# A change to a kernel

A Trainium2 kernel in Tile. Each change is traced through the code before it is run; then its result is given, and at the end why.

## The inputs

From the reference program:

~~~python
D_MODEL = 1024
BATCH = 1
SEQ = 1024
DEPTH = 2
N_MIXERS = 2
N_A_LAYERS = (DEPTH + 1) // 2
N_B_LAYERS = DEPTH // 2
NORM_EPS = 1e-5
D_FF = 4 * D_MODEL
N_MOD = 6
S5_WIDTH = D_MODEL
S5_GROUP = 16
S5_GROUPS = S5_WIDTH // S5_GROUP
S5_STATE = 64
S5_CHUNK = 128
S5_DT_MIN = 0.001
S5_DT_MAX = 0.1
M2_D_INNER = 2 * D_MODEL
M2_HEADDIM = 64
M2_HEADS = M2_D_INNER // M2_HEADDIM
M2_GROUPS = 4
M2_HPG = M2_HEADS // M2_GROUPS
M2_STATE = 128
M2_CONV = 4
M2_CHUNK = 128
M2_CONV_DIM = M2_D_INNER + 2 * M2_GROUPS * M2_STATE
M2_IN_DIM = M2_D_INNER + M2_CONV_DIM + M2_HEADS
M2_DT_MIN = 0.001
M2_DT_MAX = 0.1
kernel_name = 'hybrid_s5_ssd_adaln_trunk'
~~~

The reference program's inputs, by name, type and shape:

~~~text
x: float32 [1, 1024, 1024]
c: float32 [1, 1024]
ada_w: float32 [2, 1024, 6144]
ada_b: float32 [2, 6144]
norm_mix_g: float32 [2, 1024]
norm_mlp_g: float32 [2, 1024]
mlp_w1: float32 [2, 1024, 4096]
mlp_w2: float32 [2, 4096, 1024]
s5_w_in: float32 [1, 1024, 1024]
s5_lambda_re: float32 [1, 64, 64]
s5_lambda_im: float32 [1, 64, 64]
s5_log_dt: float32 [1, 64]
s5_b_re: float32 [1, 64, 64, 16]
s5_b_im: float32 [1, 64, 64, 16]
s5_c_re: float32 [1, 64, 16, 64]
s5_c_im: float32 [1, 64, 16, 64]
s5_d: float32 [1, 1024]
s5_w_glu: float32 [1, 1024, 2048]
s5_b_glu: float32 [1, 2048]
m2_w_in: float32 [1, 1024, 5152]
m2_conv_w: float32 [1, 4, 3072]
m2_conv_b: float32 [1, 3072]
m2_dt_bias: float32 [1, 32]
m2_a_log: float32 [1, 32]
m2_d: float32 [1, 32]
m2_norm_g: float32 [1, 2048]
m2_w_out: float32 [1, 2048, 1024]
final_norm_g: float32 [1024]
~~~

## The kernel

This version passes the check below. Parts that the changes do not touch are left out, as marked.

~~~python
import math
import struct
from contextlib import ExitStack
from types import SimpleNamespace
import concourse.bass as bass
import concourse.tile as tile
from concourse import mybir
from concourse.masks import make_identity
from concourse._compat import with_exitstack
F32 = mybir.dt.float32
F32R = mybir.dt.float32r
I32 = mybir.dt.int32
AF = mybir.ActivationFunctionType
ALU = mybir.AluOpType
PSUM = bass.MemoryType.PSUM
DRAM = bass.MemoryType.DRAM
P = 128
D = 1024
L = 1024
HT = 512
KT = D // P
EARLY = 5
DOWN = "b11", "t3", "t2", "b22", "t1", "t4", "b21"
UPS = 14
EPS = 1e-5
MAGIC = 12582912.0
TWO_PI = 6.283185
C_ADAB = 0
C_GMIX = 96
C_GMLP = 112
C_GFIN = 128
C_BGLU = 136
C_CONVW = 152
C_CONVB = 248
C_D = 272
C_NG = 288
C_N = 304
def bits(v):
    return struct.unpack("I", struct.pack("f", v))[0]
def unbits(v):
    return struct.unpack("f", struct.pack("I", v))[0]
def half_of(half):
    return slice(half * HT, half * HT + HT)
def blk(i, n=P):
    return slice(i * n, i * n + n)
def psum(K):
    K.turn += 1
    i = K.turn % (6 if K.wide else 4)
    if i >= 4:
        return K.pw.tile([P, 512], F32, tag="pw", name="pd")
    return (K.ps if i < 2 or not K.psb else K.psb).tile([P, 512], F32, tag="ps", name="pd")
def psw(K):
    return K.pw.tile([P, 512], F32, tag="pw", name="pm")
def tmp(K, name):
    return K.tmp.tile([P, 512], F32, tag="t", bufs=6, name=name)
def split(K, hi, lo, src):
    K.nc.scalar.copy(hi, src)
    K.nc.vector.tensor_tensor(lo, src, hi.bitcast(F32), op=ALU.subtract)
def unit(K, src, n=1024):
    return unit_of(K, unit_raw(K, src, n), n)
def unit_raw(K, src, n=1024):
    raw = K.raw.tile([P, 1024], F32, tag="raw", name="raw")[:, 0:n]
    K.nc.sync.dma_start(raw, src)
    return raw
def unit_of(K, raw, n=1024):
    K.wturn = (K.wturn + 1) % len(K.wring)
    wt = K.wring[K.wturn]
    hi = wt.tile([P, 1024], F32R, tag="whi", name="whi")[:, 0:n]
    lo = wt.tile([P, 1024], F32R, tag="wlo", name="wlo")[:, 0:n]
    split(K, hi, lo, raw)
    return hi, lo
def unit_ring(K, *pools):
    K.wring, K.wturn = list(pools), -1
def mm3(K, ps, terms, start=True, stop=True, more=False):
    n = len(terms)
    for i, (wh, wl, xh, xl) in enumerate(terms):
        K.nc.tensor.matmul(ps, wh, xh, start=start and i == 0, stop=False, skip_group_check=more)
        K.nc.tensor.matmul(ps, wh, xl, start=False, stop=False, skip_group_check=more)
        K.nc.tensor.matmul(ps, wl, xh, start=False, stop=stop and i == n - 1, skip_group_check=more)
def project(K, u, h, half, p=None, ks=range(KT)):
    p = p or psum(K)
    wh, wl = u
    terms = [(wh[:, blk(k)], wl[:, blk(k)], *h[k][half]) for k in ks]
    mm3(K, p, terms, ks[0] == 0, ks[-1] == KT - 1)
    return p
def rsqrt(K, y, v):
    V = K.nc.vector
    n = v.shape[1]
    i = K.tmp.tile([P, n], I32, tag="rsi", name="rsi")
    t = K.tmp.tile([P, n], F32, tag="rst", name="rst")
    V.tensor_scalar(i, v.bitcast(I32), 1, None, op0=ALU.logical_shift_right)
# ... lines 92 to 95 left out
        V.tensor_tensor(t, t, v, op=ALU.mult)
        V.scalar_tensor_tensor(y, t, 1.5, yy, op0=ALU.add, op1=ALU.mult)
        yy = y
def pss(K):
    return K.pss.tile([P, 512], F32, tag="pss", name="pn")
def spread(K, y, bank=pss):
    pb = bank(K)
    for j in range(4):
        K.nc.tensor.matmul(pb[:, blk(j)], y[:, j:j + 1].to_broadcast([P, P]), K.ident, start=True, stop=True)
    return pb
def rstd_half(K, xs, bank=pss, between=lambda: None):
    nc = K.nc
    ss = tmp(K, "ss")
    for k, xa in enumerate(xs):
        if k == 0:
            nc.scalar.activation(ss, xa, AF.Square)
        else:
            sq = tmp(K, "sq")
            nc.scalar.activation(sq, xa, AF.Square)
            nc.vector.tensor_tensor(ss, ss, sq, op=ALU.add)
    pt = pss(K)
    for j in range(4):
        nc.tensor.matmul(pt[:, j:j + 1], ss[:, blk(j)], K.ones, start=True, stop=True)
    v = K.tmp.tile([P, 4], F32, tag="rsv", name="rsv")
    nc.vector.tensor_scalar(v, pt[:, 0:4], 1.0 / D, EPS, op0=ALU.mult, op1=ALU.add)
    y = K.tmp.tile([P, 4], F32, tag="rsy", name="rsy")
    rsqrt(K, y, v)
    between()
    return spread(K, y, bank)
def rstd_first(K, x):
    nc = K.nc
    pr = [psw(K), psw(K)]
    for k in range(KT):
        for f in range(2):
            sq = tmp(K, "sq")
            nc.scalar.activation(sq, x[k][f], AF.Square)
            nc.tensor.matmul(pr[f][0:1], K.ones, sq, start=k == 0, stop=k == KT - 1)
    pt = columns(K, pr, 8)
    v = K.tmp.tile([P, 8], F32, tag="rfv", name="rfv")
    nc.vector.tensor_scalar(v, pt[:, 0:8], 1.0 / D, EPS, op0=ALU.mult, op1=ALU.add)
    y = K.tmp.tile([P, 8], F32, tag="rfy", name="rfy")
    rsqrt(K, y, v)
    return [spread(K, y[:, f * 4:f * 4 + 4], psw) for f in range(2)]
def norm_steps(K, x, half, each, bank, order):
    nc = K.nc
    ss = K.br.tile([P, HT], F32, tag="ss", name="ss", bufs=1)
    for n, k in enumerate(order):
        if n == 0:
            nc.scalar.activation(ss, x[k][half], AF.Square)
        else:
            sq = tmp(K, "sq")
            nc.scalar.activation(sq, x[k][half], AF.Square)
            nc.vector.tensor_tensor(ss, ss, sq, op=ALU.add)
        yield
    yield
    pt = bank(K)
    for j in range(4):
        nc.tensor.matmul(pt[:, j:j + 1], ss[:, blk(j)], K.ones, start=True, stop=True)
    v = K.tmp.tile([P, 4], F32, tag="rsv", name="rsv")
    nc.vector.tensor_scalar(v, pt[:, 0:4], 1.0 / D, EPS, op0=ALU.mult, op1=ALU.add)
    y = K.tmp.tile([P, 4], F32, tag="rsy", name="rsy")
    rsqrt(K, y, v)
    for _ in range(4):
        yield
    pb = spread(K, y, bank)
    yield
    for k in order:
        each(k, pb)
        yield
def norm_tile(K, x, h, pb, G, sh):
    t = tmp(K, "nt")
    K.nc.vector.scalar_tensor_tensor(t, x, G, pb, op0=ALU.mult, op1=ALU.mult)
    shift_split(K, t, h, sh)
def shift_split(K, t, h, sh):
    hi, lo = h
    K.nc.scalar.activation(hi, t, AF.Identity, bias=sh)
    K.nc.vector.scalar_tensor_tensor(lo, t, sh, hi.bitcast(F32), op0=ALU.add, op1=ALU.subtract)
def h_tile(K, k, half, s, dtype=F32R):
    nm = f"h{k}{half}{'hl'[s]}"
    return K.hp.tile([P, HT], dtype, tag=nm, name=nm)
def h_half(K, h, half):
    for k in range(KT):
        h[k][half] = (h_tile(K, k, half, 0), h_tile(K, k, half, 1))
def h_new():
    return [[None, None] for _ in range(KT)]
def x_tiles(pool, order=range(KT)):
    x = h_new()
    for k in order:
        for f in range(2):
            x[k][f] = pool.tile([P, HT], F32, tag=f"x{k}{f}", name=f"x{k}{f}")
    return x
def x_load(K, x, src, ks=range(KT)):
    for k in ks:
        for f in range(2):
            K.nc.sync.dma_start(x[k][f], src[k, :, half_of(f)])
def together(main, other, ratio):
    for _ in main:
        for _ in range(ratio):
            next(other, None)
def drain(gen):
    for _ in gen:
        pass
def mod_rows(K, pool, c):
    nc = K.nc
    t = K.raw.tile([P, 1024], F32, tag="raw", name="craw")
    nc.sync.dma_start(t, c.to_broadcast([P, D]))
    K.cond = pool.tile([P, D], F32, name="cond")
    nc.scalar.activation(K.cond, t, AF.Tanh, scale=0.5)
    nc.vector.scalar_tensor_tensor(K.cond, K.cond, 1.0, t, op0=ALU.add, op1=ALU.mult)
def mod_setup(K):
    nc = K.nc
    cc, tc = K.tmp.tile([P, 8], F32, tag="cc", name="cc"), K.tmp.tile([P, 8], F32, tag="ct", name="ct")
    nc.scalar.dma_start(cc, K.io.ccol)
    nc.scalar.activation(tc, cc, AF.Tanh, scale=0.5)
    K.condc = K.const.tile([P, 8], F32, name="condc")
    nc.vector.scalar_tensor_tensor(K.condc, tc, 1.0, cc, op0=ALU.add, op1=ALU.mult)
    K.mod = K.const.tile([P, 96], F32, name="mod")
    K.G = K.const.tile([P, 32], F32, name="G")
def mod_block(K, ada, i, j):
    nc = K.nc
    o = i * 48 + j * 8
    acc = K.tmp.tile([P, 8], F32, tag="macc", name="macc")
    for k in range(8):
        mod_dot(K, ada[i, j * 8 + k], acc[:, k:k + 1])
        if k < 7:
            yield
    m = K.mod[:, o:o + 8]
    nc.vector.scalar_tensor_tensor(
        m, acc, 0.5, K.cst[:, C_ADAB + o:C_ADAB + o + 8], op0=ALU.mult, op1=ALU.add
    )
    if j in (1, 4):
        s = i * 2 + (j == 4)
        g0 = (C_GMLP if j == 4 else C_GMIX) + i * 8
        nc.vector.scalar_tensor_tensor(
            K.G[:, s * 8:s * 8 + 8], m, 1.0, K.cst[:, g0:g0 + 8], op0=ALU.add, op1=ALU.mult
        )
    yield
def mod_dot(K, w, acc):
    pool, bufs = (K.adap, K.nada) if K.adap else (K.raw, 4)
    r = pool.tile([P, 1024], F32, tag="ada" if K.adap else "raw", name="ada", bufs=bufs)
    K.nc.sync.dma_start(r, w)
    K.nc.vector.scalar_tensor_tensor(r, r, 1.0, K.cond, op0=ALU.mult, op1=ALU.mult, accum_out=acc)
def columns(K, rows, n):
    nc = K.nc
    row = K.wt.tile([P, 1024], F32, tag="whi", name="row")
    for f, r in enumerate(rows):
        nc.scalar.copy(row[0:1, half_of(f)], r[0:1])
    pt = pss(K)
    for j in range(n):
        nc.tensor.matmul(pt[:, j:j + 1], row[0:1, blk(j)], K.ones[0:1], start=True, stop=True)
    return pt
def mod_first(K):
    nc, V, io = K.nc, K.nc.vector, K.io
    def tile():
        return K.adap.tile([P, 1024], F32, tag="ada", name="ada", bufs=K.nada)
    blocks, rows = [], []
    for j in range(4):
        t = tile().rearrange("p (k c) -> p k c", k=2)
        nc.sync.dma_start(t, io.ada0[2 * j:2 * j + 2, :, 0:HT].rearrange("k p c -> p k c"))
        blocks.append(t)
    for i in list(range(4, 16)):
        t = tile()
        nc.sync.dma_start(t, io.ada[0, i])
        rows.append((i, t))
    pr = psum(K)
    for k in range(KT):
        nc.tensor.matmul(
            pr[0:1], K.condc[:, k:k + 1], blocks[k // 2][:, k % 2], start=k == 0, stop=k == KT - 1
        )
    pt = columns(K, [pr], 4)
    acc = K.tmp.tile([P, 16], F32, tag="mac0", name="mac0", bufs=1)
    for i, r in rows:
        V.scalar_tensor_tensor(r, r, 1.0, K.cond, op0=ALU.mult, op1=ALU.mult, accum_out=acc[:, i:i + 1])
    for n, (src, a, b) in enumerate(((pt, 0, 4), (acc, 4, 8), (acc, 8, 16))):
        V.scalar_tensor_tensor(
            K.mod[:, a:b], src[:, a:b], 0.5, K.cst[:, C_ADAB + a:C_ADAB + b], op0=ALU.mult, op1=ALU.add
        )
    V.scalar_tensor_tensor(
        K.G[:, 0:8], K.mod[:, 8:16], 1.0, K.cst[:, C_GMIX:C_GMIX + 8], op0=ALU.add, op1=ALU.mult
    )
def mod_gate(K, ada, k):
    V = K.nc.vector
    acc = K.tmp.tile([P, 1], F32, tag="mac1", name="mac1")
    mod_dot(K, ada[0, 16 + k], acc)
    m = K.mod[:, 16 + k:17 + k]
    V.scalar_tensor_tensor(m, acc, 0.5, K.cst[:, C_ADAB + 16 + k:C_ADAB + 17 + k], op0=ALU.mult, op1=ALU.add)
    V.tensor_scalar(K.g1h[:, k:k + 1], m, 0.5, None, op0=ALU.mult)
def mods(K, ada, i, js):
    for j in js:
        yield from mod_block(K, ada, i, j)
def modv(K, i, j):
    return K.mod[:, i * 48 + j * 8:i * 48 + j * 8 + 8]
def up_save(K, x, half, save):
    for k in range(KT):
        K.nc.gpsimd.dma_start(save[k, :, half_of(half)], x[k][half])
def up_first(K, x, G, sh, save):
    nc, V = K.nc, K.nc.vector
    h = h_new()
    h_half(K, h, 0)
    up_save(K, x, 0, save)
    pb = rstd_half(K, [x[k][0] for k in range(KT)])
    for k in range(KT):
        t, (hi, lo) = x[k][0], h[k][0]
        V.scalar_tensor_tensor(t, t, G[:, k:k + 1], pb, op0=ALU.mult, op1=ALU.mult)
        nc.scalar.activation(hi, t, AF.Identity, bias=sh[:, k:k + 1])
        V.scalar_tensor_tensor(lo, t, sh[:, k:k + 1], hi.bitcast(F32), op0=ALU.add, op1=ALU.subtract)
    return SimpleNamespace(b11=[h[k][0] for k in range(4)], b21=[h[4 + k][0] for k in range(4)])
def up_second(K, pan, pool, x, G, sh, save):
    nc, V = K.nc, K.nc.vector
    def panel(nm):
        return [
            tuple(pool.tile([P, HT], F32R, tag=f"{nm}{j}{s}", name=f"{nm}{j}{s}") for s in "hl") for j in range(4)
        ]
    pan.b22 = [(h_tile(K, 4 + j, 1, 0), h_tile(K, 4 + j, 1, 1)) for j in range(4)]
    pan.t1 = [(h_tile(K, j, 1, 0), h_tile(K, j, 1, 1)) for j in range(4)]
    pan.t4, pan.t3, pan.t2 = panel("t4"), panel("t3"), panel("t2")
    up_save(K, x, 1, save)
    dsh = K.tmp.tile([P, 4], F32, tag="dsh", name="dsh")
    V.tensor_tensor(dsh, sh[:, 4:8], sh[:, 0:4], op=ALU.subtract)
    pb = rstd_half(K, [x[k][1] for k in range(KT)])
    for _ in range(4):
        yield
    for j in range(4):
        t11, t12, t21, t22 = x[j][0], x[j][1], x[4 + j][0], x[4 + j][1]
        for k in (j, 4 + j):
            V.scalar_tensor_tensor(x[k][1], x[k][1], G[:, k:k + 1], pb, op0=ALU.mult, op1=ALU.mult)
        V.tensor_tensor(t11, t12, t11, op=ALU.subtract)
        t2 = tmp(K, "t2")
# ... lines 324 to 343 left out
def of_pair(m):
    i = m // 2 * 4 + m % 2
    return i, i + 2
class Up:
    def __init__(self, K, w1, bscr, sscr, cscr):
        self.K, self.w1, self.bscr, self.sscr, self.cscr = K, w1, bscr, sscr, cscr
    def bank(self, m):
        K = self.K
        return (K.ps if m % 4 < 2 else K.psb).tile([P, 512], F32, tag="ps", name="px")
    def second_bank(self):
        return self.K.pw.tile([P, 512], F32, tag="pw", name="pv")
    def product(self, p, u, o, panel, start):
        w = [a[:, o:o + HT] for a in u]
        mm3(self.K, p, [(w[0][:, blk(j)], w[1][:, blk(j)], *panel[j]) for j in range(4)], start, more=True)
    def held(self, p, name, to=None):
        t = tmp(self.K, name)
        if to is None:
            self.K.nc.scalar.copy(t, p)
        else:
            self.K.nc.vector.tensor_tensor(t, to, p, op=ALU.add)
        return t
    def act(self, t, p=None, on_act=False):
        nc = self.K.nc
        if p is not None:
            nc.vector.tensor_tensor(t, t, p, op=ALU.add)
        if on_act:
            nc.scalar.activation(t, t, AF.Relu)
            nc.scalar.activation(t, t, AF.Square)
        else:
            nc.vector.scalar_tensor_tensor(t, t, 0.0, t, op0=ALU.max, op1=ALU.mult)
        return t
    def put(self, nm, m, t):
        self.K.nc.gpsimd.dma_start(self.bscr[DOWN.index(nm)][m // 2][m % 2], t)
    def minus(self, nm, m, a, b, to=None):
        t = to if to is not None else self.K.to.tile([P, HT], F32, tag="tt", name="tt", bufs=4)
        self.K.nc.vector.tensor_tensor(t, a, b, op=ALU.subtract)
        self.put(nm, m, t)
        return t
    def early(self, m, pan):
        nc = self.K.nc
        u0 = unit(self.K, self.w1[of_pair(m)[0]])
        X, Z = self.bank(m), self.second_bank()
        self.product(X, u0, 0, pan.b11, True)
        s1 = self.held(X, "s1")
        nc.gpsimd.dma_start(self.sscr[m], s1)
        self.product(Z, u0, HT, pan.b21, True)
        nc.gpsimd.dma_start(self.cscr[m], self.act(self.held(Z, "s1z", s1), None, True))
    def sums(self, m, pool, late):
        K, V, g = self.K, self.K.nc.vector, SimpleNamespace(m=m)
        r0, r1 = g.raws = [unit_raw(K, self.w1[i]) for i in of_pair(m)]
        g.u0 = unit_of(K, r0) if late else None
        a22 = pool.tile([P, 1024], F32R, tag="br", name="a22", bufs=2)
        g.a22 = a22[:, 0:HT], a22[:, HT:]
        split(K, *g.a22, r1[:, HT:])
        V.tensor_tensor(r1[:, HT:], r1[:, 0:HT], r1[:, HT:], op=ALU.add)
        V.tensor_tensor(r1[:, 0:HT], r0[:, 0:HT], r1[:, 0:HT], op=ALU.subtract)
        V.tensor_tensor(r0[:, 0:HT], r1[:, HT:], r0[:, 0:HT], op=ALU.subtract)
        V.tensor_tensor(r0[:, HT:], r0[:, HT:], r0[:, 0:HT], op=ALU.subtract)
        return g
    def units(self, g):
        g.u1 = unit_of(self.K, g.raws[0])
        g.u2 = unit_of(self.K, g.raws[1])
    def begin(self, g, pan):
        K, m = self.K, g.m
# ... lines 408 to 423 left out
    def middle(self, g, pan):
        K, m = self.K, g.m
        if not g.u0:
            g.b12 = self.K.to.tile([P, HT], F32, tag="b12", name="b12", bufs=2)
            K.nc.sync.dma_start(g.b12, self.cscr[m])
        self.product(g.X, g.u2, HT, pan.t1, False)
        g.b21 = self.act(g.s7, g.X, not g.u0)
        self.put("b21", m, g.b21)
        self.product(g.W, g.a22, 0, pan.t4, False)
        g.b22 = self.act(g.s2, g.W, not g.u0)
        self.put("b22", m, g.b22)
        self.minus("t3", m, g.b22, g.b12)
    def last(self, g, pan):
        self.product(g.X, g.u1, HT, pan.b22, False)
    def finish(self, g):
        K, m = self.K, g.m
        if g.s is None:
            b11 = K.to.tile([P, HT], F32, tag="b12", name="r", bufs=2)
            K.nc.scalar.activation(b11, g.X, AF.Relu)
            self.act(b11)
        else:
            b11 = self.act(g.s, g.X, True)
        self.put("b11", m, b11)
        t1 = self.minus("t1", m, g.b12, b11, g.b12)
        t2 = self.minus("t2", m, g.b22, t1)
        self.minus("t4", m, g.b21, t2)
def mlp_down(K, pool, x, bscr, w2, gate, xscr, mid, extra):
    nc, V = K.nc, K.nc.vector
    held = [h_tile(K, p % 8, 0, p // 8, F32) for p in range(16)]
    A11, A12, A21, A22 = range(4)
    def block(s, a, i):
        return w2[s, i, :, a * 256:a * 256 + 256].rearrange("i p c -> p i c")
    def raw_w(q, s, after):
# ... lines 457 to 464 left out
        for a in ((A21,), (A22,), (A12,), (A21, A22), (A22,), (A12,))[q - 1]:
            t = K.raw.tile([P, 1024], F32, tag="raw", name="raw")
# ... lines 467 to 471 left out
    def raw_b(q, s):
        if q == 0:
            t = K.raw.tile([P, 1024], F32, tag="raw", name="br")
        else:
            t = (K.wz, pool)[s // 2 % 2].tile([P, 1024], F32, tag="br", name="br", bufs=2)
        t = t.rearrange("p (a t) -> p a t", a=2)
        nc.sync.dma_start(t, bscr[q][s].rearrange("a p t -> p a t"))
        return t
    def split_w(q, s, raw):
        wt = K.wring[(K.wturn + 1) % len(K.wring)]
# ... lines 482 to 486 left out
        K.wturn = (K.wturn + 1) % len(K.wring)
        hi = wt.tile([P, 1024], F32R, tag="whi", name="whi")
        lo = wt.tile([P, 1024], F32R, tag="wlo", name="wlo")
# ... lines 490 to 497 left out
    def split_w3(s, raw):
        for j in range(2):
            c = half_of(j)
            V.tensor_tensor(raw[:, c], raw[:, c], held[2 * s + j], op=ALU.subtract)
    def split_b(s, t):
        b = []
        for j in range(2):
            k = (2 * s + j) % 8
            b.append((h_tile(K, k, 1, 0), h_tile(K, k, 1, 1)))
            split(K, *b[j], t[:, j])
        return b
    steps = [(q, s) for q in range(7) for s in range(8)]
    raws, ready = {}, {}
    def load(n, after=None):
        if n < len(steps):
            raws[n] = raw_w(*steps[n], after), raw_b(*steps[n])
    def prepare(n):
        if n < len(steps):
            q, s = steps[n]
            w, b = raws.pop(n)
            if q == 3:
                split_w3(s, w[0])
            ready[n] = split_w(q, s, w), split_b(s, b)
    def evacuate(q, i, p):
        def add(m, f):
            V.scalar_tensor_tensor(x[m][f], p, gate[:, m:m + 1], x[m][f], op0=ALU.mult, op1=ALU.add)
        a, b = 2 * i, 2 * i + 1
        for m, f in (
            ((a, 1),), ((b, 0), (b, 1)), ((b, 1),), ((a, 0),), ((b, 0), (a, 0)), ((b, 1),), ((a, 1),)
        )[q]:
            add(m, f)
    def banks(q):
        if q in (0, 6):
            return [(K.ps if i < 2 else K.psb).tile([P, HT], F32, tag="ps", name="py") for i in range(4)]
        if q in (1, 3, 5):
            return [psw(K) if i < 3 else pss(K) for i in range(4)]
# ... lines 534 to 538 left out
    X = None
    back = [(k, 1) for k in range(0, KT, 2)] + [(k, f) for k in range(1, KT, 2) for f in range(2)]
    back += [(k, 0) for k in range(0, KT, 2)]
    for n, (q, s) in enumerate(steps):
# ... lines 543 to 552 left out
        if s == 0:
            X = X if q == 4 or q == 2 else banks(q)
            if q == 0:
                first = X
            if q in (2, 4):
                X = first
# ... lines 559 to 568 left out
        if q == 4 and s == 7:
            norms = mid(0, lambda K: K.ps.tile([P, 512], F32, tag="ps", name="pn"), range(KT))
# ... lines 571 to 593 left out
def accumulate(K, us, a, f, m, x, gate, to=None):
    p = psum(K)
    wh, wl = us[m // 2]
    o = (m % 2) * 4
    mm3(K, p, [(wh[:, blk(o + k)], wl[:, blk(o + k)], *a[f, k]) for k in range(4)])
    o = (to or x)[m][f]
    K.nc.vector.scalar_tensor_tensor(o, p, gate[:, m:m + 1], x[m][f], op0=ALU.mult, op1=ALU.add)
def exp_acc(K, pool, x, n, minus_one=False):
    V = K.nc.vector
    def T(nm, dt=F32):
        return pool.tile([P, n], dt, tag=f"ea_{nm}{n}", bufs=1, name=f"ea_{nm}")
# ... lines 605 to 607 left out
    V.tensor_scalar(k, xc, 1.4426950408889634, MAGIC, op0=ALU.mult, op1=ALU.add)
    V.tensor_scalar(k, k, MAGIC, None, op0=ALU.subtract)
# ... lines 610 to 612 left out
    V.tensor_scalar(p, r, fact[8], None, op0=ALU.mult)
    for i in range(7, 0, -1):
        V.scalar_tensor_tensor(p, p, fact[i], r, op0=ALU.add, op1=ALU.mult)
    V.tensor_scalar(k, k, 127.0, None, op0=ALU.add)
    V.tensor_copy(ki, k)
    V.tensor_scalar(ki, ki, 23, None, op0=ALU.logical_shift_left)
    s = ki.bitcast(F32)
    V.tensor_tensor(p, p, s, op=ALU.mult)
    V.tensor_tensor(e, p, s, op=ALU.add)
# ... lines 622 to 626 left out
def sines(K, out, t, turn, bias, u):
    V = K.nc.vector
    V.tensor_scalar(u, t, turn, MAGIC, op0=ALU.add, op1=ALU.add)
    V.scalar_tensor_tensor(u, u, MAGIC, t, op0=ALU.subtract, op1=ALU.subtract)
    K.nc.scalar.activation(out, u, AF.Sin, bias=bias, scale=-TWO_PI)
def s5_tables(K, keep, pool, Lm):
    nc, V, S = K.nc, K.nc.vector, SimpleNamespace()
    def T(nm, n=64):
        return pool.tile([P, n], F32, name=nm, tag=nm, bufs=1)
    def KT_(nm, n=64):
        return keep.tile([P, n], F32, name=nm, tag=nm, bufs=1)
# ... lines 638 to 643 left out
        V.tensor_scalar(b, t, TWO_PI, None, op0=ALU.mult)
        o[nm] = (t, b)
    S.sgn, S.nsgn, S.quarter = KT_("sgn", 1), KT_("nsgn", 1), KT_("quarter", 1)
# ... lines 647 to 652 left out
    V.tensor_tensor(a, re, dt, op=ALU.mult)
    V.tensor_tensor(th, im, dt, op=ALU.mult)
# ... lines 655 to 657 left out
    V.tensor_scalar(k, k, MAGIC, None, op0=ALU.subtract)
# ... lines 659 to 665 left out
    mag = pool.tile([P, 64, 9], F32, name="mag", tag="mag", bufs=1)
# ... lines 667 to 672 left out
    S.rho = KT_("rho")
    V.tensor_copy(S.rho, mag[:, :, 8])
    it = pool.tile([P, 132], I32, name="iti", tag="iti", bufs=1)
    nc.gpsimd.iota(it, pattern=[[1, 132]], base=0, channel_multiplier=0)
    S.iota = KT_("iota", 132)
    V.tensor_copy(S.iota, it)
    ph = pool.tile([P, 64, 9], F32, name="ph", tag="ph", bufs=1)
# ... lines 680 to 685 left out
    S.R = []
    for nm in "12":
        r = keep.tile([P, 64, 9], F32, name="R" + nm, tag="R" + nm, bufs=1)
        u = pool.tile([P, 64, 9], F32, name="su", tag="su", bufs=1)
        sines(K, r, ph, *o[nm], u)
        V.tensor_tensor(r, r, mag, op=ALU.mult)
        S.R.append(r)
    S.phi, kk = KT_("phi"), T("phik")
    V.tensor_scalar(kk, rt, 8.0, MAGIC, op0=ALU.mult, op1=ALU.add)
    V.tensor_scalar(kk, kk, MAGIC, None, op0=ALU.subtract)
    V.scalar_tensor_tensor(S.phi, rt, 8.0, kk, op0=ALU.mult, op1=ALU.subtract)
    s2, nr, ni = T("s2"), T("nr"), T("ni")
    nc.scalar.activation(s2, rt, AF.Sin, scale=TWO_PI / 2)
    nc.scalar.activation(ni, rt, AF.Sin, scale=TWO_PI)
    V.tensor_tensor(s2, s2, s2, op=ALU.mult)
    V.tensor_tensor(s2, s2, m1, op=ALU.mult)
    V.scalar_tensor_tensor(nr, s2, -2.0, em1, op0=ALU.mult, op1=ALU.add)
    V.tensor_tensor(ni, ni, m1, op=ALU.mult)
    den, t = T("den"), T("dent")
    V.tensor_tensor(den, re, re, op=ALU.mult)
    V.tensor_tensor(t, im, im, op=ALU.mult)
    V.tensor_tensor(den, den, t, op=ALU.add)
    V.reciprocal(den, den)
    S.q, S.qx = [keep.tile([P, 2, 64], F32, name=nm, tag=nm, bufs=1) for nm in ("q", "qx")]
    for i, (x1, y1, op) in enumerate(((nr, ni, ALU.add), (ni, nr, ALU.subtract))):
        q, t2 = S.q[:, i], T(f"qt{i}")
        V.tensor_tensor(q, x1, re, op=ALU.mult)
        V.tensor_tensor(t2, y1, im, op=ALU.mult)
        V.tensor_tensor(q, q, t2, op=op)
        V.tensor_tensor(q, q, den, op=ALU.mult)
    V.tensor_scalar(S.qx[:, 0], S.q[:, 1], -1.0, None, op0=ALU.mult)
    V.tensor_copy(S.qx[:, 1], S.q[:, 0])
    S.d = KT_("s5d")
    nc.sync.dma_start(S.d[0:16], K.io.s5_d)
    return S
def s5_front(K, S, pool, outp, m):
    nc, V, io = K.nc, K.nc.vector, K.io
    def TT(o, a, b, op):
        V.tensor_tensor(o, a, b, op=op)
    def T(shape, tag, bufs=1):
        return pool.tile(shape, F32, name=tag, tag=tag, bufs=bufs)
    BC = T([P, 4, 8, 16], "BC", 2)
# ... lines 728 to 735 left out
    nc.scalar.activation(Cs, Cs, AF.Identity, scale=S.sgn)
    def cplx(out, X, Y1, Y2, qs):
        sh = [P, 4, 16, 8]
        t = T(sh, "ct")
        out = out[:, qs]
        TT(out, X[:, 0, qs].unsqueeze(3).to_broadcast(sh), Y1[:, qs].unsqueeze(2).to_broadcast(sh), ALU.mult)
        TT(t, X[:, 1, qs].unsqueeze(3).to_broadcast(sh), Y2[:, qs].unsqueeze(2).to_broadcast(sh), ALU.mult)
        TT(out, out, t, ALU.add)
    R1, R2 = [r[:, gs, :] for r in S.R]
    G = SimpleNamespace()
    G.ET = outp.tile([P, 8, 16, 8], F32, name="ET", tag="ET", bufs=2)
    G.Fa = outp.tile([P, 8, 16, 8], F32, name="Fa", tag="Fa", bufs=3)
# ... lines 748 to 757 left out
    kp = K.raw.tile([P, 1024], F32, tag="raw", name="kp")[0:16].rearrange("p (t g h) -> p t g h", t=8, g=8)
    for qd in range(2):
        qs = blk(qd, 4)
        cplx(G.ET, bb, R1[:, :, 7::-1], R2[:, :, 7::-1], qs)
        cplx(G.Fa, Cs, R1[:, :, 1:9], R2[:, :, 1:9], qs)
        pk, p0 = pss(K), pss(K)
        for g in range(4):
            gg = qd * 4 + g
            nc.tensor.matmul(p0[0:16, blk(g, 16)], G.ET[:, gg, :, 7], F0[:, gg], start=True, stop=True)
            nc.tensor.matmul(
                pk[0:16, blk(g)], G.ET[:, gg, :, 7], G.Fa[:, gg].rearrange("p h t -> p (h t)"), start=True, stop=True
            )
        TT(kp[:, 0, qs], dI[:, qs], p0[0:16, 0:64].rearrange("p (g h) -> p g h", g=4), ALU.add)
        pk4 = pk[0:16, :].rearrange("p (g h t) -> p t g h", g=4, t=8)
        nc.scalar.copy(kp[:, 1:8, qs, :], pk4[:, 0:7])
    ks = K.kscr[m % 2]
    row = ks[:, :, 0:1024]
    skew = bass.AP(tensor=row.tensor, offset=row.offset, ap=[[8 * 2048, 16], [2048 + 128, 8], [1, 1024]])
    nc.gpsimd.dma_start(skew, kp.rearrange("p t g h -> p (t g h)").unsqueeze(1).to_broadcast([16, 8, 1024]))
    return G
def s5_back(K, S, G, pool, outp, m):
    nc, V = K.nc, K.nc.vector
    def T(shape, tag, bufs=1):
        return pool.tile(shape, F32, name=tag, tag=tag, bufs=bufs)
    def O(shape, tag, bufs=2):
        return outp.tile(shape, F32, name=tag, tag=tag, bufs=bufs)
    M = T([P, 1024], "M")
    nc.gpsimd.dma_start(M, K.kscr[m % 2][:, :, 0:1024].rearrange("h s x -> (h s) x"))
    G.M = O([P, 8, 16, 8], "Mp")
    nc.scalar.copy(G.M, M.rearrange("p (t g h) -> p g h t", t=8, g=8))
    G.Fb = O([P, 8, 16, 8], "Fb")
    nc.gpsimd.dma_start(G.Fb[0:64], G.Fa[64:128])
    nc.gpsimd.dma_start(G.Fb[64:128], G.Fa[0:64])
    G.E = O([P, 8, 192], "E")
    for qd in range(2):
        qs = blk(qd, 4)
        pe = pss(K)
        for g in range(4):
            nc.tensor.transpose(pe[:, blk(g)], G.ET[:, qd * 4 + g].rearrange("p h s -> p (h s)"), K.ident)
        pe3 = pe.rearrange("p (g s) -> p g s", g=4)
        nc.scalar.copy(G.E[:, qs, 0:128], pe3)
        nc.scalar.copy(G.E[:, qs, 128:192], pe3[:, :, 0:64])
    t, u = T([P, 8, 128], "tph"), T([P, 8, 128], "su")
    for g in range(8):
        nc.scalar.activation(t[:, g, :], S.iota[:, 0:128], AF.Identity, scale=S.phi[:, m * 8 + g:m * 8 + g + 1])
    V.tensor_scalar(u, t, MAGIC, None, op0=ALU.add)
    V.scalar_tensor_tensor(u, u, MAGIC, t, op0=ALU.subtract, op1=ALU.subtract)
    nc.scalar.activation(t, u, AF.Abs)
    G.co, G.si = [], []
    for qd in range(2):
        qs = blk(qd, 4)
        co, si = O([P, 4, 128], "co", 3), O([P, 4, 128], "si", 3)
        nc.scalar.activation(si, u[:, qs], AF.Sin, scale=S.nsgn)
        nc.scalar.activation(co, t[:, qs], AF.Sin, scale=-TWO_PI, bias=S.quarter)
        G.co.append(co)
        G.si.append(si)
def s5_uproj(K, h, w):
    nc = K.nc
    def put(us, f, p):
        nc.scalar.copy(us[:, :, blk(f, 64)], p.rearrange("p (c s) -> p s c", s=8))
    def new():
        return K.raw.tile([P, 1024], F32, tag="raw", name="us").rearrange("p (s c) -> p s c", s=8)
    u = [unit(K, w[0]), unit(K, w[1])]
    p = [psum(K), psum(K)]
    for k in range(KT):
        for i in range(2):
            project(K, u[i], h, 0, p[i], [k])
    both = [new(), new()]
    for i in range(2):
        put(both[i], 0, p[i])
    yield
    for i in range(2):
        put(both[i], 1, project(K, u[i], h, 1))
        nc.scalar.dma_start(K.uscr[i], both[i])
        if i == 0:
            ahead = unit(K, w[2])
        yield
    for m in range(2, KT):
        u = ahead
        if m < KT - 1:
            ahead = unit(K, w[m + 1])
        us = new()
        for f in range(2):
            put(us, f, project(K, u, h, f))
            if f == 0:
                yield
        nc.scalar.dma_start(K.uscr[m], us)
        yield
def s5_main(K, S, G, outp, m):
    nc, V = K.nc, K.nc.vector
    def TT(o, a, b, op):
        V.tensor_tensor(o, a, b, op=op)
    def quad(t):
        return t.rearrange("p (g c) -> p g c", g=4)
    U = outp.tile([P, 8, 128], F32, tag="U", name="U", bufs=2)
    nc.sync.dma_start(U, K.uscr[m].rearrange("(g h) s c -> (h s) g c", h=16))
    for qd in range(2):
        g0 = m * 8 + qd * 4
        qs = blk(qd, 4)
        p1, p2 = psw(K), psw(K)
        for g in range(4):
            gg = qd * 4 + g
            nc.tensor.matmul(p1[:, blk(g)], G.E[:, gg, 0:128], U[:, gg, :], start=True, stop=True)
            nc.tensor.matmul(p2[:, blk(g)], G.E[:, gg, 64:192], U[:, gg, :], start=True, stop=True)
        qa, qb = quad(tmp(K, "qa")), quad(tmp(K, "qb"))
        TT(qa, quad(p1), G.co[qd], ALU.mult)
        TT(qb, quad(p2), G.si[qd], ALU.mult)
        TT(qa, qa, qb, ALU.add)
        for g in range(4):
            V.tensor_tensor_scan(
                qb[:, g, :], S.rho[:, g0 + g:g0 + g + 1].to_broadcast([P, 128]), qa[:, g, :], 0.0,
                op0=ALU.mult, op1=ALU.add,
            )
# ... lines 871 to 873 left out
        py = psw(K)
# ... lines 875 to 887 left out
def s5_gather(K, g, m):
    nc, V = K.nc, K.nc.vector
    t = K.raw.tile([P, 1024], F32, tag="raw", name="gfm").rearrange("p (t c) -> p t c", t=8)
    nc.sync.dma_start(t, K.gscr[m].rearrange("g h t c -> (g h) t c"))
    for f in range(2):
        g[m][f] = (h_tile(K, m, f, 0), h_tile(K, m, f, 1))
        hi, lo = [a.rearrange("p (c t) -> p t c", t=8) for a in g[m][f]]
        src = t[:, :, blk(f, 64)]
        nc.scalar.copy(hi, src)
        V.tensor_tensor(lo, src, hi.bitcast(F32), op=ALU.subtract)
def glu_units(K, w, m):
    return [unit(K, w[i]) for i in (m, 8 + m)]
def glu(K, x, src, g, w, us, begun, ada, mid):
    nc, V = K.nc, K.nc.vector
    bg = K.cst[:, C_BGLU:C_BGLU + 16]
# ... lines 903 to 924 left out
def ssd_setup(K, keep, pool, h):
    nc, V, S, io = K.nc, K.nc.vector, SimpleNamespace(), K.io
    def TT(o, a, b, op):
        V.tensor_tensor(o, a, b, op=op)
    def T(nm, sh=(P, 256), dt=F32):
        return pool.tile(list(sh), dt, name=nm, tag=nm, bufs=1)
    def KP(nm, sh=(P, 256)):
        return keep.tile(list(sh), F32, name=nm, tag=nm, bufs=1)
    S.tri = KP("tri", (P, P))
    V.memset(S.tri, 1.0)
    nc.gpsimd.affine_select(
        S.tri, S.tri, pattern=[[1, P]], compare_op=ALU.is_ge, fill=0.0, base=0, channel_multiplier=-1
    )
    ones = T("ones", (P, P))
# ... lines 939 to 951 left out
    pt = psum(K)
# ... lines 953 to 960 left out
    V.tensor_scalar(z, e, 2.0, None, op0=ALU.add)
# ... lines 962 to 967 left out
    V.scalar_tensor_tensor(p, p, 2.0, z, op0=ALU.add, op1=ALU.mult)
    S.dt = KP("dt")
    V.scalar_tensor_tensor(S.dt, v, 0.0, p, op0=ALU.max, op1=ALU.add)
# ... lines 971 to 979 left out
    pc, pr = psum(K), psum(K)
# ... lines 981 to 984 left out
    S.cs, S.ncs, S.cdec, S.ddt = KP("cs"), KP("ncs"), KP("cdec"), KP("ddt")
# ... lines 986 to 991 left out
    rows = T("rows")
# ... lines 993 to 996 left out
def ssd_proj(K, pool, h, g):
    nc, V, io = K.nc, K.nc.vector, K.io
    def start(i):
        cr = pool.tile([P, 3 + L], F32, tag="cr", name="cr", bufs=2)
        acc = pool.tile([P, L], F32, tag="cacc", name="cacc", bufs=2)
        V.memset(cr[:, 0:3], 0.0)
        return i, unit(K, io.w_xbc[i]), cr, acc
    def half(t, f):
        i, u, cr, acc = t
        p = project(K, u, h, f)
        nc.scalar.copy(cr[:, 3 + f * HT:3 + f * HT + HT], p)
        nc.scalar.activation(acc[:, half_of(f)], p, AF.Identity, scale=K.cw[:, i, 3:4], bias=K.cb[:, i:i + 1])
# ... lines 1009 to 1022 left out
        i, u, cr, acc = t
# ... lines 1024 to 1041 left out
def ssd_group(K, S, pool, g):
    nc, V = K.nc, K.nc.vector
    dcol = K.cst[:, C_D:C_D + 16]
    def TT(o, a, b, op):
        V.tensor_tensor(o, a, b, op=op)
    def T(nm, sh, bufs=1):
        return pool.tile(sh, F32, name=nm, tag=nm, bufs=bufs)
# ... lines 1049 to 1059 left out
        px, pb = psw(K), psw(K)
# ... lines 1061 to 1067 left out
        Lm = T("L", [P, 8, P], 2)
# ... lines 1069 to 1084 left out
        py = psw(K)
# ... lines 1086 to 1127 left out
def ssd_out(K, x, src, gate, x1, mid):
    nc, V = K.nc, K.nc.vector
    ng = K.cst[:, C_NG:C_NG + 16]
    def begin(g):
        if g == 3:
            K.wturn = -1
        us = [unit(K, K.io.w_out[g * 4 + i]) for i in range(4)]
        v = K.tmp.tile([P, 8], F32, tag="ov", name="ov")
        y = K.tmp.tile([P, 8], F32, tag="oy", name="oy")
        V.tensor_scalar(v, K.ssq[:, blk(g, 8)], 1.0 / 512, 4 * EPS, op0=ALU.mult, op1=ALU.add)
        rsqrt(K, y, v)
        return g, us, y, {}
    def rows(t, f):
        g, _, y, _ = t
        pb = spread(K, y[:, f * 4:f * 4 + 4])
        for j in range(4):
            yr = tmp(K, "yr")
            nc.sync.dma_start(yr, K.yscr[g * 4 + j, :, half_of(f)])
            V.scalar_tensor_tensor(yr, yr, ng[:, g * 4 + j:g * 4 + j + 1], pb, op0=ALU.mult, op1=ALU.mult)
            yield j, yr
    def half(t, f, it=None):
        for j, yr in it or rows(t, f):
            t[3][f, j] = (h_tile(K, j, f, 0), h_tile(K, j, f, 1))
            split(K, *t[3][f, j], yr)
# ... lines 1152 to 1175 left out
def trunk(ctx: ExitStack, tc: tile.TileContext, io, out):
    nc = tc.nc
    K = SimpleNamespace(nc=nc, tc=tc, io=io, turn=-1, psb=None, wide=False, adap=None, nada=2, nact=7)
    def perm(name, **kw):
        return ctx.enter_context(tc.tile_pool(name=name, **kw))
    K.const = perm("const", bufs=1)
    K.tmp = perm("tmp", bufs=2)
    K.raw = perm("raw", bufs=4)
    K.wt = perm("wt", bufs=2)
    unit_ring(K, K.wt)
    K.pw = perm("pw", bufs=3, space=PSUM)
    K.hp = perm("hp", bufs=1)
    dr = perm("dr", bufs=1, space=DRAM)
    def scr(name, shape):
        return dr.tile(shape, F32, name=name)
    K.uscr = scr("uscr", [8, P, 8, 128])
    K.kscr = [scr(f"kscr{i}", [16, 8, 2048]) for i in range(2)]
    K.gscr = scr("gscr", [8, 8, 16, 8, 128])
    K.csr = scr("csr", [256, P])
    K.xscr = scr("xscr", [24, P, L])
    K.zscr = scr("zscr", [16, P, L])
    K.yscr = scr("yscr", [16, P, L])
    K.rscr = scr("rscr", [8, P, L])
# ... lines 1199 to 1202 left out
    def right(name, n=1):
        return tc.alloc_tile_pool(name=name, bufs=n, side="right", reuse_waits="tile")
    def banks(name, n):
        return tc.alloc_tile_pool(name=name, bufs=n, space=PSUM, reuse_waits="tile")
    def left(name, n=1):
        return tc.alloc_tile_pool(name=name, bufs=n, reuse_waits="tile")
    def mlp(i, x, xa, up, pan, gate, mid, cond=None, mods=(), gates=()):
# ... lines 1210 to 1212 left out
        for t in ("whi", "wlo"):
            K.wz.tile([P, 1024], F32R, tag=t, name=t, bufs=2)
# ... lines 1215 to 1217 left out
        for m in range(17):
            ahead = up.sums(m + 1, K.wz, m + 1 >= UPS) if m < 15 else None
            if now:
                up.begin(now, pan)
            if done:
                up.last(done, pan)
            if ahead:
                up.units(ahead)
            if done:
                up.finish(done)
            if now:
                up.middle(now, pan)
            if m >= 4:
                next(gates, None)
# ... lines 1232 to 1236 left out
        K.br = right("br" + str(i))
        K.adap = K.br if cond else None
        mlp_down(
            K, K.br, x, K.bscr[i], io.w2[i], gate, K.hscr[i], lambda *a: mid(x, *a), lambda: next(mods, None)
        )
        drain(mods)
# ... lines 1243 to 1246 left out
    K.wide = False
    K.ps, K.pss = banks("ps", 2), banks("pss5", 3)
    keep5 = tc.alloc_tile_pool(name="keep5", bufs=1, reuse_waits="tile")
    xp = right("x0")
    x0 = [xp.tile([P, 1024], F32, tag=f"x0{k}", name=f"x0{k}") for k in range(KT)]
    for k in range(KT):
        nc.sync.dma_start(x0[k], io.x[k])
    t5 = right("tab5")
    Lm = t5.tile([P, 3, 64], F32, name="lam", tag="lam", bufs=1)
    nc.scalar.dma_start(Lm, io.lam.rearrange("a p g -> p a g"))
    K.cst = K.const.tile([P, C_N], F32, name="cst")
    nc.scalar.dma_start(K.cst, io.cst)
    mod_setup(K)
    K.ident = K.const.tile([P, P], F32, name="ident")
    make_identity(nc, K.ident)
    K.ones = K.const.tile([P, 1], F32, name="ones")
    nc.vector.memset(K.ones, 1.0)
    K.g1h = K.const.tile([P, 8], F32, name="g1h")
    K.bgh = K.const.tile([P, 8], F32, name="bgh")
    nc.vector.tensor_scalar(K.bgh, K.cst[:, C_BGLU + 8:C_BGLU + 16], 0.5, None, op0=ALU.mult)
    conv = K.const.tile([P, 120], F32, name="conv")
    nc.vector.tensor_scalar(conv, K.cst[:, C_CONVW:C_CONVW + 120], 0.5, None, op0=ALU.mult)
    K.cw = conv[:, 0:96].rearrange("p (i t) -> p i t", t=4)
    K.cb = conv[:, 96:120]
    K.ssq = K.const.tile([P, 32], F32, name="ssq")
    mod_rows(K, xp, io.c)
    x = [[t[:, half_of(f)] for f in range(2)] for t in x0]
    K.adap, K.nada = right("md"), 8
    pb = rstd_first(K, x)
    mod_first(K)
    h = h_new()
    for f in range(2):
        h_half(K, h, f)
        for k in range(KT):
            nc.vector.scalar_tensor_tensor(x[k][f], x[k][f], K.G[:, k:k + 1], pb[f], op0=ALU.mult, op1=ALU.mult)
            shift_split(K, x[k][f], h[k][f], K.mod[:, k:k + 1])
    K.adap.release()
    K.adap, K.nada = None, 2
    S = s5_tables(K, keep5, t5, Lm)
    t5.release()
    xp.release()
    gen5 = right("gen5")
    main5 = right("main5")
    g = h_new()
    up = s5_uproj(K, h, io.s5_w_in)
    G = {}
    def front(m):
        if m < 8:
            G[m] = s5_front(K, S, gen5, main5, m)
    def back(m):
        if m < 8:
            s5_back(K, S, G[m], gen5, main5, m)
    next(up)
    next(up)
    next(up)
    z = tmp(K, "kz")[:, 0:448]
    nc.vector.memset(z, 0.0)
    for ks in K.kscr:
        before = ks[:, :, 0:896].rearrange("h s (r x) -> (h s) r x", r=2)
        nc.sync.dma_start(before, z.unsqueeze(1).to_broadcast([P, 2, 448]))
    front(0)
    back(0)
    front(1)
    for m in range(8):
        mn = s5_main(K, S, G[m], main5, m)
        next(mn)
        next(up, None)
        drain(mn)
        back(m + 1)
        front(m + 2)
        next(up, None)
        if m == 6:
            us = glu_units(K, io.s5_w_glu, 0)
    K.pss.release()
    K.psb, K.pss = banks("psb", 2), banks("pss", 1)
    for k in range(EARLY):
        s5_gather(K, g, k)
    begun = [[project(K, u, g, f, ks=range(EARLY)) for u in us] for f in range(2)]
    for p in (main5, gen5, keep5):
        p.release()
    K.wy, K.wx = left("wy"), left("wx0", 2)
    unit_ring(K, K.wt, K.wt, K.wx, K.wx, K.wy)
    K.wturn = 1
    us += glu_units(K, io.s5_w_glu, 1)
    for m in range(EARLY, KT):
        s5_gather(K, g, m)
    cond = right("cond")
    mod_rows(K, cond, io.c)
    K.wide = True
    xa = right("xa0")
    x = x_tiles(xa, range(KT - 1, -1, -1))
    mod0 = mods(K, io.ada, 0, (3, 4))
    def entry(i, x, G, sh):
        up = Up(K, io.w1[i], K.bscr[i], K.sscr, K.cscr)
        def mid(f):
            if f == 0:
                up.pan = up_first(K, x, G, sh, K.hscr[i])
            else:
                K.wx.release()
                K.tp = left("tp" + str(i))
                unit_ring(K, K.wt, K.wt, K.wy)
                m = 0
                for _ in up_second(K, up.pan, K.tp, x, G, sh, K.hscr[i]):
                    up.early(m, up.pan)
                    m += 1
                assert m == UPS
# ... lines 1353 to 1362 left out
    def mid(x, f, bank, order):
        G, sh = K.G[:, 16:24], modv(K, 1, 0)
        def each(k, pb):
            h1[k][f] = (h_tile(K, k, f, 0), h_tile(K, k, f, 1))
            norm_tile(K, x[k][f], h1[k][f], pb, G[:, k:k + 1], sh[:, k:k + 1])
            nc.gpsimd.dma_start(K.rscr[k, :, half_of(f)], x[k][f])
        return norm_steps(K, x, f, each, bank, order)
# ... lines 1370 to 1384 left out
    S = next(setup)
# ... lines 1386 to 1389 left out
    sp = right("ssd")
    def upto(pr, n):
        for left in pr:
            if left <= n:
                return
# ... lines 1395 to 1430 left out
    def final(x, f, bank, order):
        def each(k, pb):
            t = tmp(K, "ot")
            gf = K.cst[:, C_GFIN + k:C_GFIN + k + 1]
            nc.vector.scalar_tensor_tensor(t, x[k][f], gf, pb, op0=ALU.mult, op1=ALU.mult)
            nc.sync.dma_start(out[k, :, half_of(f)], t)
        return norm_steps(K, x, f, each, bank, order)
# ... lines 1438 to 1440 left out
def layout(i):
    import numpy as np
    def units(w):
        m = w.shape[1] // P
        return w.reshape(KT, P, m, P).transpose(2, 1, 0, 3).reshape(m, P, 1024)
    def pairs(w):
        n = w.shape[0] // 512
        return w.reshape(n, 4, P, 4, 2, P).transpose(0, 3, 2, 4, 1, 5).reshape(n, 4, P, 1024)
    def cols(v):
        return v.reshape(-1, P).T
    def both(a):
        return np.concatenate([a, a], axis=0)
    def states(re, im):
        o = np.stack([both(re.transpose(1, 0, 2)), both(im.transpose(1, 0, 2))], 1)
        return o.reshape(P, 2, 8, 8, 16).transpose(2, 0, 1, 3, 4)
# ... lines 1456 to 1490 left out
def kernel(**inputs):
# ... lines 1492 to 1497 left out
    for name, a in arrays.items():
        setattr(io, name, nc.dram_tensor(f"in_{name}", a.shape, mybir.dt.from_np(a.dtype), kind="ExternalInput").ap())
    out = nc.dram_tensor("out", (KT, P, L), F32, kind="ExternalOutput").ap()
# ... lines 1501 to 1505 left out
~~~

## The check

Each version is built for the chip and then run in the instruction-level simulator with its race detector on. The run must end, and the outputs must be finite and agree with the reference within bounds. A version can fail by a data race, a semaphore race, a deadlock, NaN or inf, wrong values, a read of memory that it has not written, or a refusal by the build. The simulator fills memory that was never written with NaN and refuses most reads of bytes that still belong to an earlier tile. Tile gives a tile its slot at its first write; tiles of one tag take their slots in the order in which the code first writes them, while other ready work may be reordered; a deadlock over slots is found when the kernel is built.

## Change 1, to the kernel above

~~~diff
--- before.py
+++ after.py
@@ -130,7 +130,7 @@
             sq = tmp(K, "sq")
             nc.scalar.activation(sq, x[k][f], AF.Square)
             nc.tensor.matmul(pr[f][0:1], K.ones, sq, start=k == 0, stop=k == KT - 1)
-    pt = columns(K, pr, 8)
+    pt = columns(K, pr)
     v = K.tmp.tile([P, 8], F32, tag="rfv", name="rfv")
     nc.vector.tensor_scalar(v, pt[:, 0:8], 1.0 / D, EPS, op0=ALU.mult, op1=ALU.add)
     y = K.tmp.tile([P, 8], F32, tag="rfy", name="rfy")
@@ -235,44 +235,63 @@
     r = pool.tile([P, 1024], F32, tag="ada" if K.adap else "raw", name="ada", bufs=bufs)
     K.nc.sync.dma_start(r, w)
     K.nc.vector.scalar_tensor_tensor(r, r, 1.0, K.cond, op0=ALU.mult, op1=ALU.mult, accum_out=acc)
-def columns(K, rows, n):
+def columns(K, rows):
     nc = K.nc
-    row = K.wt.tile([P, 1024], F32, tag="whi", name="row")
+    pt = pss(K)
     for f, r in enumerate(rows):
-        nc.scalar.copy(row[0:1, half_of(f)], r[0:1])
-    pt = pss(K)
-    for j in range(n):
-        nc.tensor.matmul(pt[:, j:j + 1], row[0:1, blk(j)], K.ones[0:1], start=True, stop=True)
+        row = tmp(K, "row")
+        nc.scalar.copy(row[0:1], r[0:1])
+        for j in range(4):
+            o = pt[:, f * 4 + j:f * 4 + j + 1]
+            nc.tensor.matmul(o, row[0:1, blk(j)], K.ones[0:1], start=True, stop=True)
     return pt
-def mod_first(K):
+def mod_first(K, units):
     nc, V, io = K.nc, K.nc.vector, K.io
     def tile():
         return K.adap.tile([P, 1024], F32, tag="ada", name="ada", bufs=K.nada)
-    blocks, rows = [], []
+    blocks, rows = [], {}
     for j in range(4):
         t = tile().rearrange("p (k c) -> p k c", k=2)
         nc.sync.dma_start(t, io.ada0[2 * j:2 * j + 2, :, 0:HT].rearrange("k p c -> p k c"))
         blocks.append(t)
-    for i in list(range(4, 16)):
-        t = tile()
-        nc.sync.dma_start(t, io.ada[0, i])
-        rows.append((i, t))
+    gb, gh = [K.tmp.tile([P, 8], F32, tag=t, name=t, bufs=1) for t in ("fgb", "fgh")]
+    g0 = K.cst[:, C_GMIX:C_GMIX + 8]
+    V.scalar_tensor_tensor(gb, K.cst[:, C_ADAB + 8:C_ADAB + 16], 1.0, g0, op0=ALU.add, op1=ALU.mult)
+    V.tensor_scalar(gh, g0, 0.5, None, op0=ALU.mult)
+    for i in (8, 9, 10, 11):
+        rows[i] = tile()
+        nc.sync.dma_start(rows[i], io.ada[0, i])
+    units()
     pr = psum(K)
     for k in range(KT):
         nc.tensor.matmul(
             pr[0:1], K.condc[:, k:k + 1], blocks[k // 2][:, k % 2], start=k == 0, stop=k == KT - 1
         )
-    pt = columns(K, [pr], 4)
+    pt = columns(K, [pr])
+    V.scalar_tensor_tensor(
+        K.mod[:, 0:4], pt[:, 0:4], 0.5, K.cst[:, C_ADAB:C_ADAB + 4], op0=ALU.mult, op1=ALU.add
+    )
     acc = K.tmp.tile([P, 16], F32, tag="mac0", name="mac0", bufs=1)
-    for i, r in rows:
-        V.scalar_tensor_tensor(r, r, 1.0, K.cond, op0=ALU.mult, op1=ALU.mult, accum_out=acc[:, i:i + 1])
-    for n, (src, a, b) in enumerate(((pt, 0, 4), (acc, 4, 8), (acc, 8, 16))):
-        V.scalar_tensor_tensor(
-            K.mod[:, a:b], src[:, a:b], 0.5, K.cst[:, C_ADAB + a:C_ADAB + b], op0=ALU.mult, op1=ALU.add
-        )
-    V.scalar_tensor_tensor(
-        K.G[:, 0:8], K.mod[:, 8:16], 1.0, K.cst[:, C_GMIX:C_GMIX + 8], op0=ALU.add, op1=ALU.mult
-    )
+    def row(i):
+        if i not in rows:
+            rows[i] = tile()
+            nc.sync.dma_start(rows[i], io.ada[0, i])
+        r, a = rows[i], acc[:, i:i + 1]
+        V.scalar_tensor_tensor(r, r, 1.0, K.cond, op0=ALU.mult, op1=ALU.mult, accum_out=a)
+        if i < 8:
+            nc.scalar.activation(
+                K.mod[:, i:i + 1], a, AF.Identity, scale=0.5, bias=K.cst[:, C_ADAB + i:C_ADAB + i + 1]
+            )
+        else:
+            k = i - 8
+            nc.scalar.activation(
+                K.G[:, k:k + 1], a, AF.Identity, scale=gh[:, k:k + 1], bias=gb[:, k:k + 1]
+            )
+    for k in range(KT):
+        if k >= 4:
+            row(k)
+        row(8 + k)
+        yield k
 def mod_gate(K, ada, k):
     V = K.nc.vector
     acc = K.tmp.tile([P, 1], F32, tag="mac1", name="mac1")
@@ -811,13 +830,12 @@
         nc.scalar.activation(co, t[:, qs], AF.Sin, scale=-TWO_PI, bias=S.quarter)
         G.co.append(co)
         G.si.append(si)
-def s5_uproj(K, h, w):
+def s5_uproj(K, h, w, u):
     nc = K.nc
     def put(us, f, p):
         nc.scalar.copy(us[:, :, blk(f, 64)], p.rearrange("p (c s) -> p s c", s=8))
     def new():
         return K.raw.tile([P, 1024], F32, tag="raw", name="us").rearrange("p (s c) -> p s c", s=8)
-    u = [unit(K, w[0]), unit(K, w[1])]
     p = [psum(K), psum(K)]
     for k in range(KT):
         for i in range(2):
@@ -1271,24 +1289,26 @@
     K.ssq = K.const.tile([P, 32], F32, name="ssq")
     mod_rows(K, xp, io.c)
     x = [[t[:, half_of(f)] for f in range(2)] for t in x0]
+    S = s5_tables(K, keep5, t5, Lm)
     K.adap, K.nada = right("md"), 8
     pb = rstd_first(K, x)
-    mod_first(K)
-    h = h_new()
-    for f in range(2):
-        h_half(K, h, f)
-        for k in range(KT):
-            nc.vector.scalar_tensor_tensor(x[k][f], x[k][f], K.G[:, k:k + 1], pb[f], op0=ALU.mult, op1=ALU.mult)
-            shift_split(K, x[k][f], h[k][f], K.mod[:, k:k + 1])
+    h, u = h_new(), []
+    def norm(f, k):
+        h[k][f] = (h_tile(K, k, f, 0), h_tile(K, k, f, 1))
+        nc.vector.scalar_tensor_tensor(x[k][f], x[k][f], K.G[:, k:k + 1], pb[f], op0=ALU.mult, op1=ALU.mult)
+        shift_split(K, x[k][f], h[k][f], K.mod[:, k:k + 1])
+    for k in mod_first(K, lambda: u.extend(unit(K, io.s5_w_in[m]) for m in range(2))):
+        norm(0, k)
+    for k in range(KT):
+        norm(1, k)
     K.adap.release()
     K.adap, K.nada = None, 2
-    S = s5_tables(K, keep5, t5, Lm)
     t5.release()
     xp.release()
     gen5 = right("gen5")
     main5 = right("main5")
     g = h_new()
-    up = s5_uproj(K, h, io.s5_w_in)
+    up = s5_uproj(K, h, io.s5_w_in, u)
     G = {}
     def front(m):
         if m < 8:
~~~

### Trace

1. The hunks in order.
 - `rstd_first`: the call becomes `columns(K, pr)`.
 - `columns`: loses `n`. The row moves from `K.wt` tag `whi` ([P,1024]) to `tmp` tag `t` ([P,512]), one per source bank; output column is `f * 4 + j`.
 - `mod_first`: becomes a generator taking `units`. It adds tmp tags `fgb` and `fgh`, loads rows 8 to 11 first and the others on demand in tag `ada`, and writes `K.mod` and `K.G` column by column on ScalarE. `K.mod[:, 8:16]` is no longer written.
 - `s5_uproj`: takes `u` as an argument, dropping its own two `unit` calls.
 - `trunk`: `s5_tables` moves ahead of `right("md")`; `norm(f, k)` replaces `h_half` and the loop; units 0 and 1 are made inside `mod_first`.

2. `columns` from `rstd_first`: `pr` holds two `psw` banks. For f=0 `nc.scalar.copy(row[0:1], r[0:1])` copies 1x512 into a 1x512 row. Its four matmuls write pt columns 0 to 3; f=1 writes 4 to 7. The reader is `pt[:, 0:8]`, so all eight are written. Only partition 0 of `row` is written, and only `row[0:1, blk(j)]` is read, with j at most 3, ending at column 512. Each matmul has `start=True` in the same bank. Could a later start damage an earlier column? The Trainium skill's PSUM page states that it clears bits and not data, and none of these columns accumulates further. Nothing is lost.

3. The other call has `[pr]`, so f=0 only and pt columns 0 to 3. The reader is `pt[:, 0:4]`. `pr` was written over `pr[0:1]`, all 512 columns, by eight matmuls of N=512. The shapes match.

4. Tag `t` has 6 slots. `rstd_first` first writes 16 `sq` tiles, each freed by its matmul, then row f=0 and row f=1, then `mod_first` writes one row. Could a row wait on a slot that only a later row frees? Each row's readers are four matmuls waiting only on that row's copy and on `pt`. `pt` takes one of 3 `pss` slots. The `rstd_first` one is freed by the `tensor_scalar` into `v`. No cycle.

5. PSUM: pw 3 banks, ps 2, pss5 3, total 8. `pr` takes pw slots 0 and 1. `spread` takes slot 2 and then slot 0, which frees after the row copies. These stay held as `pb[0]`, `pb[1]` through the norms. No `psw` call lies between that and the last `norm(1, 7)`; `mod_first` uses `psum` and `pss`. After the norms the first `psw` is in `s5_main`. No wait is circular.

6. Tag `ada`, 8 slots. Writes in code order: blocks 0 to 3 (slots 0 to 3), rows 8, 9, 10, 11 (slots 4 to 7). The loop at k=0 runs `row(8)` and yields; k=1 to 3 run rows 9 to 11. At k=4 `row(4)` is new and needs a slot freed by the block matmuls or by an earlier row, whose last use is `V.scalar_tensor_tensor(r, r, ...)`, then `row(12)`. k=5 takes rows 5 and 13, k=6 rows 6 and 14, k=7 rows 7 and 15, each in a slot that a block or an earlier row has freed. Could a DMA wait at the head of the sync queue block what frees its slot? `row(4)`'s DMA waits on matmuls needing only the four block DMAs, `condc` and a ps bank, or on an earlier row's `V.scalar_tensor_tensor` needing that row's DMA and `K.cond`, all issued earlier in code. The DMAs for units 0 and 1 also come before it. The chain runs forward only.

7. Arithmetic. Old G was `(0.5*acc + b + 1) * g0`. New: `gb = (b + 1) * g0` from `C_ADAB + 8:C_ADAB + 16`, `gh = 0.5 * g0`, and Identity gives `acc * gh + gb`, identical up to rounding. For i in 4 to 7, `0.5 * a + cst[C_ADAB + i]` equals the old line. Columns 0 to 3 come from pt as before. The ScalarE page of the Trainium skill allows [128,1] pointers for scale and bias; all are SBUF fp32.

8. First reads of G and mod. `norm(0, k)` runs after `yield k`. At k=0, G column 0 was written by `row(8)` and mod column 0 by the pt line. At k=4, `row(4)` and `row(12)` wrote mod 4 and G 4. At k=7, rows 7 and 15. `norm(1, k)` runs after exhaustion. Every column precedes its reader. Does anything read `K.mod[:, 8:16]`? Apart from `mod_block`, the only printed reader was the removed G line; other printed uses include `norm`, which reads columns 0 to 7, and `modv(K, 1, 0)`, and `mod_gate` starts at column 16. Some lines in glu and trunk are left out and not guessed at. `mod_block` with j=1 for layer 0 is not requested by `mods(K, io.ada, 0, (3, 4))`.

9. Does the generator body really run? `for k in mod_first(K, ...)` iterates it fully, so `K.adap.release()` comes after all `ada` tiles. `tile()` reads `K.adap` and `K.nada` while these are md and 8. `units()` runs once before the first yield, so `u` holds two pairs when `s5_uproj(K, h, io.s5_w_in, u)` is made; there `u[i]` indexes 0 and 1.

10. Held units: `whi` and `wlo` have 2 slots each in `K.wt`, and `wring` is that one pool. Units 0 and 1 fill both and stay until `s5_uproj`. Does anything ask for `whi` in between? Formerly `columns` would have done so; its row is now in `tmp`, and `columns` in `rstd_first` precedes. The first next request is `ahead = unit(K, w[2])`, after `project(K, u[0], h, 1)` in code, which is u[0]'s last reader. Slot 0 frees. The raw tiles, 4 slots, hold `craw` and two unit sources, freed by their splits.

11. `norm`: `h_tile` supplies each of 32 tags once; `x[k][f]` is scaled in place, after `rstd_first` squared it, with tracked dependencies. `scalar_tensor_tensor` has one PSUM tensor input, `pb[f]`, within the VectorE limit. All h tiles are written before `project`.

12. `s5_tables` moved: `Lm`, `K.cst`, `K.io` and `keep5` exist earlier; `t5` is open. Some of its lines are left out, but its signature takes no norm result. `S` is first used by `s5_front`. Right-side pools open x0, tab5, md and release md, tab5, x0: stack order holds.

13. Space: md lay above tab5 before as well; its 8 x 4 KiB is unchanged, and the tables sit in the same pool as earlier. The total cannot be formed, since table tags are left out. A pool claiming its whole extent when opened gives no growth except 64 bytes for `fgb` and `fgh`. If slots were claimed only at use, a rough sum (hp 64, raw 16, wt 16, tmp 13, x0 and cond 36, md 32, const 3, keep5 about 7, tables about 16) gives about 203 of about 208 KiB. That is the residual doubt.

14. Weighing: no certain fault emerged. The riskiest new access is holding units 0 and 1 in both `whi` slots across `mod_first`; `row = tmp(K, "row")` in `columns` closes it, because no other tile claims that tag meanwhile. The on-demand `ada` rows close by forward order. The forecast is a pass, with a small chance of a space refusal or an unseen reader of `K.mod[:, 8:16]`.

Verdict before the run: it passes the check (chance of passing: 85 in 100).

### Result

The version passed the check.

## Why change 1 passed

A near version deadlocked:

~~~text
DeadlockException: Deadlock detected!
Tile row_534 (needed by I-535, InstTensorCopy from kernel.py::242) is waiting for a slot of tag 'whi' of pool 'wt' (bufs=2); all of that tag's slots are held by whi_515, whi_521.
If the tiles on a line above must be live at the same time, raise bufs= for their tag or give some of them another tag.
  line 1520, in kernel: with tile.TileContext(nc) as tc:
~~~

From that version to this one:

~~~diff
--- before.py
+++ after.py
@@ -131,5 +131,5 @@
             nc.scalar.activation(sq, x[k][f], AF.Square)
             nc.tensor.matmul(pr[f][0:1], K.ones, sq, start=k == 0, stop=k == KT - 1)
-    pt = columns(K, pr, 8)
+    pt = columns(K, pr)
     v = K.tmp.tile([P, 8], F32, tag="rfv", name="rfv")
     nc.vector.tensor_scalar(v, pt[:, 0:8], 1.0 / D, EPS, op0=ALU.mult, op1=ALU.add)
@@ -236,12 +236,13 @@
     K.nc.sync.dma_start(r, w)
     K.nc.vector.scalar_tensor_tensor(r, r, 1.0, K.cond, op0=ALU.mult, op1=ALU.mult, accum_out=acc)
-def columns(K, rows, n):
+def columns(K, rows):
     nc = K.nc
-    row = K.wt.tile([P, 1024], F32, tag="whi", name="row")
+    pt = pss(K)
     for f, r in enumerate(rows):
-        nc.scalar.copy(row[0:1, half_of(f)], r[0:1])
-    pt = pss(K)
-    for j in range(n):
-        nc.tensor.matmul(pt[:, j:j + 1], row[0:1, blk(j)], K.ones[0:1], start=True, stop=True)
+        row = tmp(K, "row")
+        nc.scalar.copy(row[0:1], r[0:1])
+        for j in range(4):
+            o = pt[:, f * 4 + j:f * 4 + j + 1]
+            nc.tensor.matmul(o, row[0:1, blk(j)], K.ones[0:1], start=True, stop=True)
     return pt
 def mod_first(K, units):
@@ -267,5 +268,5 @@
             pr[0:1], K.condc[:, k:k + 1], blocks[k // 2][:, k % 2], start=k == 0, stop=k == KT - 1
         )
-    pt = columns(K, [pr], 4)
+    pt = columns(K, [pr])
     V.scalar_tensor_tensor(
         K.mod[:, 0:4], pt[:, 0:4], 0.5, K.cst[:, C_ADAB:C_ADAB + 4], op0=ALU.mult, op1=ALU.add
~~~

The riskiest place is the pair of units made inside `mod_first`. `units()` runs `unit(K, io.s5_w_in[m])` for two values of m, and the ring is `K.wt` alone, so both `whi` slots (bufs=2) are taken. They stay taken until `s5_uproj` projects with them, which needs the `h` tiles from `norm`, which need `K.mod[:, 0:4]` from `columns(K, [pr])`.

In the near version `columns` took its row by `K.wt.tile([P, 1024], F32, tag="whi", name="row")`. That row is first written after the units, so it waits for a `whi` slot whose release depends on the row itself. The message says this: `row_534`, needed by I-535, waits while `whi_515` and `whi_521` hold all of the tag's slots. The rule, that a tile waits for a free slot of its tag and the build refuses a cycle, comes from the message and the stated check.

Here `row = tmp(K, "row")` uses tag `t` with 6 slots, released by matmuls that need nothing later. The [P, 512] row fits because each source bank gets its own row and four columns.

In the passing kernel before the change, the `whi` row was safe because `s5_uproj` made its units after `mod_first` had ended.

On a chip. No chip run of this version is shown, and a pass in the simulator leaves that open.

The trace in hindsight. Step 10 decided it: units 0 and 1 "fill both" `whi` slots until `s5_uproj`, and the row "is now in `tmp`". It placed only the `rstd_first` call of `columns` before the units; the call after them is the one that would block, and step 4 covers it in `tmp`.

Step 8 holds on the printed lines: `mod_block` reads `m = K.mod[:, o:o + 8]` after writing it, which for layer 0 and j=1 is columns 8 to 15, and the step itself notes that the printed `mods(K, io.ada, 0, (3, 4))` does not request it.

Step 1 is false in part where it says that `mod_first` "writes `K.mod` and `K.G` column by column on ScalarE": `K.mod[:, 0:4]` is written by one `V.scalar_tensor_tensor` from `pt`, as step 7 has it.

Steps 8, 12 and 13 leaned on left-out lines; step 13's total was a guess. The pass settles the space doubt and an unseen reader of those columns for the check.

To carry over. When tiles are made earlier and held across other code, and hold all slots of their tag, list every first write to the same pool and tag between their creation and their last read, and check that none feeds that last read.
